# A change to a kernel

A Trainium2 kernel in Tile. Each change is traced through the code before it is run; then its result is given, and at the end why.

## The inputs

From the reference program:

~~~python
D_MODEL = 1024
BATCH = 1
SEQ = 256
DEPTH = 2
N_EVEN = (DEPTH + 1) // 2
N_ODD = DEPTH // 2
D_FF = 2816
N_MOD = 9
EPS = 1e-6
ATT_HEADS = 4
ATT_QK_DIM = 64
ATT_V_DIM = 2 * ATT_QK_DIM
QK_COLS = ATT_HEADS * 2 * ATT_QK_DIM
ATT_WIDTH = ATT_HEADS * ATT_V_DIM
Q_BLOCK = 128
POOL_WINDOWS = (2, 4, 8, 16)
POOL_GROUPS = len(POOL_WINDOWS)
POOL_WIDTH = D_MODEL // 2
POOL_GROUP_DIM = POOL_WIDTH // POOL_GROUPS
AB_IN_WIDTH = 2 * QK_COLS + ATT_WIDTH + POOL_WIDTH
MIX_WIDTH = ATT_WIDTH + POOL_WIDTH
CONV_WIDTH = D_MODEL
CONV_K = 3
DEPTH_2 = 1
ROPE_THETA = 500000.0
NORM_EPS = 1e-6
MLA_HEADS = 8
MLA_NOPE = 64
MLA_ROPE = 32
MLA_V = 64
KV_LORA = 4 * MLA_V
Q_LORA = 3 * KV_LORA
ATTN_Q_BLOCK = 128
MOBA_HEADS = 8
MOBA_HD = 64
MOBA_ROT = MOBA_HD // 4
MOBA_BLOCK = 256
MOBA_TOPK = 3
MOBA_Q_CHUNK = 32
N_GROUPS = 4
EXPERTS_PER_GROUP = 8
N_EXPERTS = N_GROUPS * EXPERTS_PER_GROUP
EXPERT_TOPK = 2
EXPERT_FF = 256
EXPERT_BLOCK = 256
IN_WIDTH = sum(IN_SPLITS)
def setup_inputs(seed=0):
    out = dict(first_inputs(seed))
    for name, value in second_inputs(seed + 1).items():
        if name != "x":
            out[name + "_2"] = value
    return out
def setup_inputs(seed=0):
    import zlib
    import numpy as np
    out = dict(_drawn_inputs(seed))
    spreads = {}
    factors = {'qk_norm_g': 3.026,
     'lambda_q1': 8.0,
     'attn_norm_2': 8.0,
     'q_norm_2': 8.0,
     'kv_norm_2': 8.0,
     'ffn_norm_2': 4.344,
     'b_router_group_2': 7.728,
     'b_router_expert_2': 8.0,
     'final_norm_2': 2.805}
    for name, (base, spread) in spreads.items():
        noise = np.random.default_rng([zlib.crc32(name.encode()), seed]).standard_normal(out[name].shape)
        drawn = base * np.exp(spread * noise) if base else spread * noise
        out[name] = jnp.asarray(drawn.astype(out[name].dtype))
    for name, factor in factors.items():
        out[name] = (out[name] * factor).astype(out[name].dtype)
    return out
~~~

## The kernel

This version passes the check below. Parts that the changes do not touch are left out, as marked.

~~~python
from contextlib import ExitStack
import concourse.bass as bass
import concourse.tile as tile
from concourse import mybir
F32 = mybir.dt.float32
F32R = mybir.dt.float32r
BF16 = mybir.dt.bfloat16
I32 = mybir.dt.int32
AF = mybir.ActivationFunctionType
ALU = mybir.AluOpType
AX = mybir.AxisListType
PSUM = bass.MemoryType.PSUM
P = 128
D = 1024
T = 256
NF = 11
EPS = 1e-6
NRAW = 3
NW = 2
NM8 = 6
CAP = 32
NEG = -1.0e30
BIG = 64.0
VEC = {}
_o = 0
for _n, _w in (("c", 8), ("norm_g", 48), ("b_ada", 144), ("gq", 1), ("gk", 1), ("subln", 1),
               ("pool_scale", 4), ("conv_w", 24), ("attn_norm", 8), ("q_norm", 6), ("kv_norm", 2),
               ("ffn_norm", 8), ("lam", 4), ("br", 36)):
    VEC[_n] = (_o, _w)
    _o += _w
NVEC = _o
CST = {}
_o = 0
for _n, _w in (("ident", 128), ("mask", 128), ("utri", 128), ("iota", 32), ("corr", 64), ("blk", 2)):
    CST[_n] = (_o, _w)
    _o += _w
NCST = _o
class K:
    def __init__(self, tc, A, out, dbg=None):
        self.tc, self.nc, self.A, self.out, self.dbg = tc, tc.nc, A, out, dbg or {}
    def debug(self, name, t):
        if name in self.dbg:
            self.nc.sync.dma_start(self.dbg[name], t)
    def build(self):
        with ExitStack() as ctx:
            tc = self.tc
            e = ctx.enter_context
            self.cp = e(tc.tile_pool(name="cp", bufs=1))
            self.raw = e(tc.tile_pool(name="raw", bufs=NRAW))
            self.wp = e(tc.tile_pool(name="wp", bufs=NW))
            self.rp = e(tc.tile_pool(name="rp", bufs=1))
            self.m8p = e(tc.tile_pool(name="m8p", bufs=NM8))
            self.tp = e(tc.tile_pool(name="tp", bufs=8))
            self.sp = e(tc.tile_pool(name="sp", bufs=3))
            self.pacc = e(tc.tile_pool(name="pacc", bufs=4, space=PSUM))
            self.pgu = e(tc.tile_pool(name="pgu", bufs=3, space=PSUM))
            self.pmi = e(tc.tile_pool(name="pmi", bufs=1, space=PSUM))
            self.body()
    def t1(self, dt=F32):
        return self.tp.tile([P, T], dt, tag="t1", name="t1", bufs=8)
    def t2(self, dt=F32):
        return self.tp.tile([P, 2 * T], dt, tag="t2", name="t2", bufs=4)
    def pp(self):
        return self.tp.tile([P, 768], F32, tag="pp", name="pp", bufs=2)
    def m8(self, dt=F32):
        t = self.m8p.tile([P, 8, T], dt, tag="m8", name="m8")
        return t[:, 0:4, :], t[:, 4:8, :]
    def gap_begin(self, a, b):
        nc = self.nc
        aH = self.m8p.tile([P, 8, T + 2], F32R, tag="m8", name="xaH")
        aL = self.m8p.tile([P, 8, T + 2], F32R, tag="m8", name="xaL")
        nc.scalar.copy(aH[:, :, T:T + 1], b.unsqueeze(2))
        nc.vector.tensor_tensor(aH[:, :, T + 1:T + 2], b.unsqueeze(2), aH[:, :, T:T + 1].bitcast(F32), op=ALU.subtract)
        return {"a": a, "b": b, "aH": aH, "aL": aL}
    def gap_chunk(self, n, k):
        nc = self.nc
        g = n["a"][:, k:k + 1]
        nc.scalar.activation(n["aH"][:, k, :T], self.xT[:, k, :], AF.Copy, scale=g)
        nc.vector.scalar_tensor_tensor(n["aL"][:, k, :T], self.xT[:, k, :], g, n["aH"][:, k, :T].bitcast(F32),
                                       op0=ALU.mult, op1=ALU.subtract)
    def gap_end(self, n, stat):
        ps = self.rstd_rows(stat)
        rb = self.tp.tile([P, T], F32, tag="rb", name="rb", bufs=1)
        self.nc.scalar.copy(rb, ps[:, :T])
        n["rb"] = rb
        n["h"] = self.h_tiles()
        for k in range(8):
            self.h_chunk(k, n["h"], rb, n["a"], n["b"], k >= 2)
    def pair(self, src0, src1, xH, xL, n, ready=None):
        w = [self.split(src0, 8, T), self.split(src1, 8, T)]
        pss = [self.gu(), self.acc(), self.gu(), self.acc()]
        mm = self.nc.tensor.matmul
        for k in range(8):
            if ready is not None and k % 2 == 0:
                ready(k // 2)
            for i in range(4):
                wh, wl = w[i // 2]
                c = slice((i % 2) * P, (i % 2) * P + P)
                mm(pss[i][:, :n], wh[:, k, c], xH[:, k, :n], start=(k == 0), stop=False, skip_group_check=True)
                mm(pss[i][:, :T], wh[:, k, c], xL[:, k, :T], start=False, stop=False, skip_group_check=True)
                mm(pss[i][:, :n], wl[:, k, c], xH[:, k, :n], start=False, stop=(k == 7), skip_group_check=True)
        return pss
    def gap_fin(self, n, ps):
        nc = self.nc
        col = self.small(1, tag="gc")
        nc.vector.tensor_reduce(col, ps[:, T:T + 2], AX.X, ALU.add)
        t = self.t1()
        nc.vector.tensor_tensor(t, ps[:, :T], n["rb"], op=ALU.mult)
        return t, col
    def a4(self, dt=F32):
        return self.tp.tile([P, 4, T], dt, tag="a4", name="a4", bufs=2)
    def small(self, w, dt=F32, tag="s"):
        return self.sp.tile([P, w], dt, tag=f"{tag}{w}", name=f"sm{w}")
    def acc(self):
        return self.pacc.tile([P, 512], F32, tag="acc", name="acc")
    def gu(self):
        return self.pgu.tile([P, 512], F32, tag="gu", name="gu")
    def mi(self):
        return self.pmi.tile([P, 512], F32, tag="mi", name="mi")
    def set_ring(self, raw, wsp):
        self.ring, self.ri, self.wring, self.wi = raw, 0, wsp, 0
    def slot(self):
        kind = self.ring[self.ri % len(self.ring)]
        self.ri += 1
        if kind == "m8":
            return self.m8p.tile([P, 2048], F32, tag="m8", name="raw")
        return self.raw.tile([P, 2048], F32, tag="raw", name="raw")
    def load(self, src, n=2048):
        r = self.slot()
        self.nc.sync.dma_start(r[:, :n], src)
        return r
    def split(self, src, nk, n):
        r = self.load(src, nk * n)
        if self.wring[self.wi % len(self.wring)] == "mix":
            wh = self.rp.tile([P, 2048], F32R, tag="mixH", name="wh")
            wl = self.rp.tile([P, 2048], F32R, tag="mixL", name="wl")
        else:
            wh = self.wp.tile([P, 2048], F32R, tag="wh", name="wh")
            wl = self.wp.tile([P, 2048], F32R, tag="wl", name="wl")
        self.wi += 1
        w = nk * n
        self.nc.scalar.copy(wh[:, :w], r[:, :w])
        self.nc.vector.tensor_tensor(wl[:, :w], r[:, :w], wh[:, :w].bitcast(F32), op=ALU.subtract)
        v = lambda t: t[:, :w].rearrange("p (k n) -> p k n", k=nk)
        return v(wh), v(wl)
    def mm3(self, out, wh, wl, xh, xl, start, stop):
        mm = self.nc.tensor.matmul
        mm(out, wh, xh, start=start, stop=False, skip_group_check=True)
        mm(out, wh, xl, start=False, stop=False, skip_group_check=True)
        mm(out, wl, xh, start=False, stop=stop, skip_group_check=True)
    def v(self, name, i=0, n=None):
        o, w = VEC[name]
        return self.vec[:, o + i:o + i + (w - i if n is None else n)]
    def k(self, name, i=0, n=None):
        o, w = CST[name]
        return self.cst[:, o + i:o + i + (w - i if n is None else n)]
    def mod_col(self, l, i):
        return self.sp.tile([P, 8], F32, tag=f"mod{i}", name="col", bufs=2)
    def bias(self, l, i):
        o = VEC["b_ada"][0] + (l * 9 + i) * 8
        return self.vec[:, o:o + 8]
    def rows_to_col(self, ps, l, i):
        nc = self.nc
        ev = self.t1()
        nc.vector.tensor_copy(ev, ps[:, :T])
        pt = self.gu()
        for h in range(2):
            nc.tensor.transpose(pt[:, h * P:h * P + P], ev[:, h * P:h * P + P], self.ident)
        col = self.mod_col(l, i)
        src = pt[:, :T].rearrange("p (h j z) -> p h j z", h=2, j=4)[:, :, :, 0]
        nc.vector.tensor_tensor(col.rearrange("p (j h) -> p h j", h=2), src, self.bias(l, i).rearrange("p (j h) -> p h j", h=2), op=ALU.add)
        return col
    def gemv_mm(self, l, i, ps):
        nc = self.nc
        for t in range(4):
            g = self.load(self.A["w_ada"][l * 9 + i - 2, t]).rearrange("p (k n) -> p k n", k=2)
            for kk in range(2):
                k = 2 * t + kk
                for j in range(4):
                    nc.tensor.matmul(ps[32 * j:32 * j + 32, :T], self.cpad[:, k, :], g[:, kk, T * j:T * j + T],
                                     start=(k == 0), stop=(k == 7), skip_group_check=True,
                                     tile_position=(0, 32 * j))
            yield
    def gemv_pieces(self, l, i, res):
        ps = self.gu()
        yield from self.gemv_mm(l, i, ps)
        res[(l, i)] = self.rows_to_col(ps, l, i)
    def gemv_steps(self, l, i, res):
        nc = self.nc
        acc = self.tp.tile([P, 1088], F32, tag="u", name="gacc", bufs=2)[:, :D]
# ... lines 191 to 224 left out
    def scale_col(self, l, n, col):
        a = self.sp.tile([P, 8], F32, tag="acol", name="acol", bufs=4)
        self.nc.vector.scalar_tensor_tensor(a, col, 1.0, self.v("norm_g", (l * 3 + n) * 8, 8), op0=ALU.add, op1=ALU.mult)
        return a
    def sq_add(self, src, stat, fold=False, last=False):
        nc = self.nc
        s = self.tp.tile([P, 512], F32, tag="sq", name="sq", bufs=3)
        nc.scalar.activation(s, src, AF.Square)
        if stat and not last:
            nc.gpsimd.tensor_tensor(stat[0][0], stat[0][0], s, op=ALU.add)
        else:
            stat.append([s, 2])
        if fold:
            t = stat[0][0]
            nc.gpsimd.tensor_tensor(t[:, :T], t[:, :T], t[:, T:], op=ALU.add)
            stat[0][1] = 1
    def col_sum(self, stat):
        st = self.mi()
        pieces = [(s, h) for s, hs in stat for h in range(hs)]
        for n, (s, h) in enumerate(pieces):
            for tt in range(2):
                self.nc.tensor.matmul(st[:, tt:tt + 1], s[:, h * T + tt * P:h * T + tt * P + P], self.ones[:, :1],
                                      start=(n == 0 and tt == 0), stop=(n == len(pieces) - 1), skip_group_check=True)
        return st
    def rsqrt(self, st, n, w=2):
        nc = self.nc
        ms = self.small(w)
        nc.vector.tensor_scalar(ms, st, 1.0 / n, EPS, op0=ALU.mult, op1=ALU.add)
        r = self.small(w, tag="r")
        nc.gpsimd.tensor_tensor(r, ms, self.mhalf[:, :w], op=ALU.pow)
        return r
    def bcast(self, rcol, ps=None):
        ps = self.mi() if ps is None else ps
        for tt in range(2):
            self.nc.tensor.transpose(ps[:, tt * P:tt * P + P], rcol[:, tt:tt + 1].to_broadcast([P, P]), self.ident)
        return ps
    def h_tiles(self):
        return (self.rp.tile([P, 8, T], F32R, tag="hH", name="hH"), self.rp.tile([P, 8, T], F32R, tag="hL", name="hL"))
    def rstd_rows(self, stat):
        return self.bcast(self.rsqrt(self.col_sum(stat)[:, :2], D))
    def h_chunk(self, k, h, rb, a, b, pool=False):
        nc = self.nc
        hH, hL = h
        t, f = self.t1(), self.t1()
        (nc.gpsimd if pool else nc.vector).tensor_tensor(t, self.xT[:, k, :], rb[:, :T], op=ALU.mult)
        if k % 2 == 0:
            nc.scalar.activation(hH[:, k, :], t, AF.Identity, bias=b[:, k:k + 1], scale=a[:, k:k + 1])
            nc.vector.tensor_scalar(f, t, a[:, k:k + 1], b[:, k:k + 1], op0=ALU.mult, op1=ALU.add)
        else:
            nc.scalar.activation(f, t, AF.Identity, bias=b[:, k:k + 1], scale=a[:, k:k + 1])
            nc.scalar.copy(hH[:, k, :], f)
        nc.vector.tensor_tensor(hL[:, k, :], f, hH[:, k, :].bitcast(F32), op=ALU.subtract)
    def split_act(self, src, oH, oL):
        nc = self.nc
        nc.scalar.copy(oH, src)
        nc.vector.tensor_tensor(oL, src, oH.bitcast(F32), op=ALU.subtract)
    def add_res(self, d, srcs, g, stat, nxt=None):
        nc = self.nc
        for j in range(2):
            x = self.xT[:, 2 * d + j, :]
            if g is None:
                nc.vector.tensor_tensor(x, srcs[j], x, op=ALU.add)
            else:
                nc.vector.scalar_tensor_tensor(x, srcs[j], g[:, 2 * d + j:2 * d + j + 1], x, op0=ALU.mult, op1=ALU.add)
        self.sq_add(self.xT[:, 2 * d:2 * d + 2, :].rearrange("p a b -> p (a b)"), stat, d == 2, d == 3)
        if nxt is not None:
            for j in range(2):
                self.gap_chunk(nxt, 2 * d + j)
    def ffn(self, l, j, n, steps, count, ready=None):
        nc = self.nc
        hH, hL = n["h"]
        accs = []
        prev = None
        per = [4 * count * (i + 1) // 8 - 4 * count * i // 8 for i in range(8)]
        def down(prev, p, last):
            aH, aL = prev
            wh, wl = self.split(self.A["ffn_wd"][l, j, p], 2, D)
            if p == 0:
                accs.extend(self.acc() for _ in range(4))
            order = ([(f, d) for f in range(2) for d in range(8)] if not last
                     else [(f, d) for d in range(8) for f in range(2)])
            for f, d in order:
                self.mm3(accs[d // 2][:, (d % 2) * T:(d % 2) * T + T], wh[:, f, d * P:d * P + P], wl[:, f, d * P:d * P + P],
                         aH[:, f, :], aL[:, f, :], start=(p == 0 and f == 0 and d % 2 == 0), stop=(last and f == 1))
        for p in range(NF):
            a4 = self.a4(F32R)
            aH, aL = a4[:, 0:2, :], a4[:, 2:4, :]
            if p == 0:
                g, u = self.A["ffn_wg"][l, j, 0], self.A["ffn_wu"][l, j, 0]
                pss = self.pair(g, u, hH, hL, T, ready) if ready else self.pair(g, u, n["aH"], n["aL"], T + 2)
            else:
                gh, gl = self.split(self.A["ffn_wg"][l, j, p], 8, T)
                uh, ul = self.split(self.A["ffn_wu"][l, j, p], 8, T)
            for f in range(2):
                s, a = self.t1(), self.t1()
                if p > 0:
                    ps = self.gu()
                    c = slice(f * P, f * P + P)
                    for z, (wh, wl) in enumerate(((gh, gl), (uh, ul))):
                        for k in range(8):
                            self.mm3(ps[:, z * T:z * T + T], wh[:, k, c], wl[:, k, c], hH[:, k, :], hL[:, k, :],
                                     start=(k == 0 and z == 0), stop=(k == 7))
                    pg, pu = ps[:, :T], ps[:, T:]
                elif ready:
                    pg, pu = pss[f][:, :T], pss[2 + f][:, :T]
                if p == 0 and not ready:
                    tg, cg = self.gap_fin(n, pss[f])
                    nc.scalar.activation(s, tg, AF.Silu, bias=cg[:, 0:1])
                    tu, cu = self.gap_fin(n, pss[2 + f])
                    nc.vector.scalar_tensor_tensor(a, tu, cu[:, 0:1], s, op0=ALU.add, op1=ALU.mult)
                else:
                    nc.scalar.activation(s, pg, AF.Silu)
                    nc.vector.tensor_tensor(a, s, pu, op=ALU.mult)
                self.split_act(a, aH[:, f, :], aL[:, f, :])
            if prev is not None:
                down(prev, p - 1, False)
            prev = (aH, aL)
            if p >= 2:
                for _ in range(per[min(p - 2, len(per) - 1)]):
# ... lines 344 to 348 left out
    def ffn_res(self, accs, g, nxt):
        hg = self.sp.tile([P, 8], F32, tag="hg", name="hg", bufs=2)
        self.nc.vector.tensor_scalar(hg, g, 0.5, None, op0=ALU.mult)
        stat = []
        for d in range(4):
            self.add_res(d, (accs[d][:, :T], accs[d][:, T:]), hg, stat, nxt)
        return stat
    def proj_pieces(self, src, nk, cols, xH, xL, evac):
        wh, wl = self.split(src, nk, cols)
        ps = self.gu()
        for f in range(cols // P):
            for k in range(nk):
                self.mm3(ps[:, f * T:f * T + T], wh[:, k, f * P:f * P + P], wl[:, k, f * P:f * P + P],
                         xH[:, k, :], xL[:, k, :], start=(k == 0 and f == 0), stop=(k == nk - 1))
            if f == cols // P - 1:
                evac(ps)
            yield
    def proj(self, src, nk, cols, xH, xL):
        got = []
        for _ in self.proj_pieces(src, nk, cols, xH, xL, got.append):
            pass
        return got[0]
    def tok_pieces(self, src, nk, cols, xH, xL, evac):
        wh, wl = self.split(src, nk, cols)
        ps = self.gu()
        for tt in range(2):
            c = slice(tt * P, tt * P + P)
            for k in range(nk):
                self.mm3(ps[:, tt * cols:tt * cols + cols], xH[:, k, c], xL[:, k, c], wh[:, k, :], wl[:, k, :],
                         start=(k == 0 and tt == 0), stop=(k == nk - 1))
            if tt == 1:
                evac(ps)
            yield
    def proj_tok(self, src, nk, cols, xH, xL):
        got = []
        for _ in self.tok_pieces(src, nk, cols, xH, xL, got.append):
            pass
        return got[0]
    def outproj(self, name, nk, xH, xL, g, order=None, nxt=None):
        order = list(range(nk)) if order is None else order
        stat = []
        for d in range(4):
            wh, wl = self.split(self.A[name][d], nk, T)
            pss = []
            for f in range(2):
                ps = self.acc()
                for i, k in enumerate(order):
                    self.mm3(ps[:, :T], wh[:, k, f * P:f * P + P], wl[:, k, f * P:f * P + P],
                             xH[:, k, :], xL[:, k, :], start=(i == 0), stop=(i == nk - 1))
                pss.append(ps[:, :T])
            self.add_res(d, pss, g, stat, nxt)
        return stat
    def mixer0(self, n, filler, steps, res):
        nc, A = self.nc, self.A
        hH, hL = n["h"]
        (qg, kr), (vt, sq0), (sq1, dT), (oS, osq) = self.m8(), self.m8(), self.m8(), self.m8()
        sq = (sq0, sq1)
        st = self.mi()
        gqk = self.small(1)
        nc.vector.tensor_tensor(gqk, self.v("gq"), self.v("gk"), op=ALU.mult)
        pss = self.pair(A["w_in_ab"][0], A["w_in_ab"][1], n["aH"], n["aL"], T + 2)
        for i in range(4):
            t, c = self.gap_fin(n, pss[i])
            nc.vector.tensor_scalar(qg[:, i, :], t, c[:, 0:1], gqk[:, 0:1], op0=ALU.add, op1=ALU.mult)
            nc.scalar.activation(sq0[:, i, :], t, AF.Square, bias=c[:, 0:1])
        next(steps, None)
        for i in range(2):
            ps = self.proj(A["w_in_ab"][2 + i], 8, T, hH, hL)
            self.set_ring(["raw", "raw", "m8"], ["w"])
            nc.vector.tensor_copy(kr[:, 2 * i:2 * i + 2, :].rearrange("p a b -> p (a b)"), ps)
            nc.scalar.activation(sq1[:, 2 * i:2 * i + 2, :].rearrange("p a b -> p (a b)"), ps, AF.Square)
            next(steps, None)
        rs = []
        for qk in range(2):
            for tt in range(2):
                for hd in range(4):
                    o = qk * 16 + tt * 8 + hd * 2
                    nc.tensor.matmul(st[:, o:o + 2], sq[qk][:, hd, tt * P:tt * P + P], self.k("blk"),
                                     start=True, stop=True, skip_group_check=True)
            rs.append(self.rsqrt(st[:, qk * 16:qk * 16 + 16], 64, 16))
        for _ in steps:
            pass
        def v_evac(i):
            def f(ps):
                nc.scalar.copy(vt.rearrange("p (t a) b -> p t (a b)", t=2)[:, :, i * T:i * T + T],
                               ps.rearrange("p (t b) -> p t b", t=2))
            return f
        scl = self.small(16, tag="scl")
        nc.vector.tensor_scalar(scl, rs[0], 0.125, None, op0=ALU.mult)
        s4 = scl.rearrange("p (t h c) -> p t h c", t=2, h=4)
        pr = self.small(2)
        lam4 = self.v("lam")
        nc.vector.tensor_tensor(pr, lam4[:, 0:2], lam4[:, 2:4], op=ALU.mult)
        pl = self.mi()
        nc.tensor.matmul(pl[:, :2], self.ones, pr, start=True, stop=True)
# ... lines 444 to 456 left out
        uT = self.tp.tile([P, 4, 272], F32, tag="u", name="uT", bufs=2)
        nc.gpsimd.memset(uT[:, :, 0:16], 0.0)
        mixH = self.rp.tile([P, 8, T], F32R, tag="mixH", name="mixH")
        mixL = self.rp.tile([P, 8, T], F32R, tag="mixL", name="mixL")
        pw = self.t2()
        nc.sync.dma_start(pw, A["pool_w"])
        v3 = vt.rearrange("p (t a) b -> p t (a b)", t=2)
        def u_evac(i):
            def f(ps):
                nc.scalar.copy(uT[:, 2 * i:2 * i + 2, 16:], ps.rearrange("p (a b) -> p a b", a=2))
            return f
        def pool(g):
            cur = uT[:, g, :]
            for i in range(g + 1):
                s = 1 << i
                nx = self.t2()[:, :272]
                nc.gpsimd.memset(nx[:, 0:16], 0.0)
                nc.vector.tensor_tensor(nx[:, 16:], cur[:, 16:], cur[:, 16 - s:272 - s], op=ALU.add)
                cur = nx
            nc.vector.tensor_tensor(cur[:, 16:32], cur[:, 16:32], self.k("corr", g * 16, 16), op=ALU.mult)
            nc.vector.scalar_tensor_tensor(dT[:, g, :], cur[:, 16:], 1.0 / (2 << g), uT[:, g, 16:], op0=ALU.mult, op1=ALU.subtract)
        def pool_mm(g):
            ps = self.gu()
            nc.tensor.matmul(ps[:, :T], pw[:, g * P:g * P + P], dT[:, g, :], start=True, stop=True)
            sc = self.v("pool_scale", g, 1)
            nc.scalar.activation(mixH[:, 4 + g, :], ps[:, :T], AF.Copy, scale=sc)
            nc.vector.scalar_tensor_tensor(mixL[:, 4 + g, :], ps[:, :T], sc, mixH[:, 4 + g, :].bitcast(F32),
                                           op0=ALU.mult, op1=ALU.subtract)
        def pools():
            for g in range(4):
                pool(g)
                pool_mm(g)
            yield
# ... lines 490 to 550 left out
        def chain(*gs):
            for g in gs:
                yield from g
        fill = chain(*(self.tok_pieces(A["w_in_ab"][4 + i], 8, T, hH, hL, v_evac(i)) for i in range(2)),
                     *(self.proj_pieces(A["w_in_ab"][6 + i], 8, T, hH, hL, u_evac(i)) for i in range(2)), pools(),
                     *(self.gemv_pieces(*i, res) for i in filler))
        self.pipeline([head(hd) for hd in range(4)], fill)
# ... lines 558 to 561 left out
    def pipeline(heads, fill):
        live, todo = [], list(heads)
        while live or todo:
            if todo:
                live.append(todo.pop(0))
            live = [h for h in live if next(h, "end") != "end"]
            next(fill, None)
    def mixer1(self, n, steps):
        nc, A = self.nc, self.A
        hH, hL = n["h"]
        o = VEC["conv_w"][0]
        for d in range(4):
            cs = self.t2()
            if d == 0:
                pss = self.pair(A["w_in_c"][4], A["w_in_c"][8], n["aH"], n["aL"], T + 2)
            else:
                pc = self.proj(A["w_in_c"][4 + d], 8, T, hH, hL)
                nc.scalar.copy(cs, pc)
                next(steps, None)
                px = self.proj(A["w_in_c"][8 + d], 8, T, hH, hL)
            next(steps, None)
            vp = self.pp()[:, :516].rearrange("p (a b) -> p a b", a=2)
# ... lines 584 to 593 left out
            for a in range(2):
# ... lines 595 to 600 left out
                ys.append(y)
            pb = self.proj(A["w_in_c"][d], 8, T, hH, hL)
            if d == 0:
                self.wring, self.wi = ["w"], 0
                mixH = self.rp.tile([P, 8, T], F32R, tag="mixH", name="mixH")
                mixL = self.rp.tile([P, 8, T], F32R, tag="mixL", name="mixL")
# ... lines 607 to 613 left out
    def attend(self, hd, q, k, scol, sconst, vt, oH, oL, state):
# ... lines 615 to 626 left out
        nm = self.small(2, tag="nm")
        if scol is None:
            nc.vector.tensor_scalar(nm, mx, -sconst, None, op0=ALU.mult)
        else:
# ... lines 631 to 633 left out
        for tt in range(2):
            n = P * (tt + 1)
            nc.scalar.activation(pb[:, offs[tt]:offs[tt] + n], s[:, offs[tt]:offs[tt] + n], AF.Exp, bias=nm[:, tt:tt + 1],
                                 scale=sconst if scol is None else scol[:, tt:tt + 1], accum_out=sm[:, tt:tt + 1])
        ri = self.small(2, tag="ri")
        nc.vector.reciprocal(ri, sm)
# ... lines 640 to 660 left out
    def block2(self, stat):
        nc, A = self.nc, self.A
        hH, hL = self.h_tiles()
        o = VEC["attn_norm"][0]
        for k in range(8):
            g = self.vec[:, o + k:o + k + 1]
            nc.scalar.activation(hH[:, k, :], self.xT[:, k, :], AF.Copy, scale=g)
            nc.vector.scalar_tensor_tensor(hL[:, k, :], self.xT[:, k, :], g, hH[:, k, :].bitcast(F32), op0=ALU.mult, op1=ALU.subtract)
        rope = self.raw.tile([P, 2048], F32, tag="raw", name="rope")
        nc.sync.dma_start(rope[:, :1024], A["rope"])
        rt = self.a4()
        nc.gpsimd.tensor_copy(rt[:, 0:2, :].rearrange("p a b -> p (a b)"), rope[:, 0:512])
        rcol = self.rsqrt(self.col_sum(stat)[:, :2], D)
        pb = self.bcast(rcol)
        rb = self.tp.tile([P, T], F32, tag="rb", name="rb", bufs=1)
# ... lines 676 to 678 left out
        cqH = self.rp.tile([P, 8, T], F32R, tag="mixH", name="cqH")
        cqL = self.rp.tile([P, 8, T], F32R, tag="mixL", name="cqL")
        def comp(i, norm, H, L, sq):
            ps = self.proj(A["w_in"][i], 8, T, hH, hL)
            for a in range(2):
                g = self.v(norm[0], norm[1] + a, 1)
                nc.scalar.activation(H[:, a, :], ps[:, a * T:a * T + T], AF.Copy, scale=g)
                nc.vector.scalar_tensor_tensor(L[:, a, :], ps[:, a * T:a * T + T], g, H[:, a, :].bitcast(F32), op0=ALU.mult, op1=ALU.subtract)
            self.sq_add(ps, sq)
        def comb(sq, n):
            st = self.col_sum(sq)
            ms = self.small(2)
            r2 = self.small(2, tag="r2")
            nc.vector.tensor_tensor(r2, rcol, rcol, op=ALU.mult)
            nc.vector.scalar_tensor_tensor(ms, st[:, :2], 1.0 / n, r2, op0=ALU.mult, op1=ALU.mult)
            nc.vector.tensor_scalar(ms, ms, EPS, None, op0=ALU.add)
            r = self.small(2, tag="r")
            nc.gpsimd.tensor_tensor(r, ms, self.mhalf[:, :2], op=ALU.pow)
            c = self.sp.tile([P, 2], F32, tag=f"comb{n}", name="comb", bufs=1)
            nc.vector.tensor_tensor(c, r, rcol, op=ALU.mult)
            return c
        m16 = [(i + 16) % 32 for i in range(32)]
        m8 = [i + 8 if i < 8 else i - 8 if i < 16 else i for i in range(32)]
        (qb, kb), (vb, vm) = self.m8(), self.m8()
        def moba(i):
            dst = qb if i < 2 else kb
            ps = self.proj(A["w_in"][4 + i], 8, T, hH, hL)
            x = self.t2()
            nc.scalar.copy(x, ps)
            for a in range(2):
                xa = x[:, a * T:a * T + T]
                s = self.t1()
                nc.vector.stream_shuffle(s, xa, m8)
                nc.vector.tensor_tensor(xa, xa, rt[:, 2, :], op=ALU.mult)
                nc.vector.tensor_tensor(s, s, rt[:, 3, :], op=ALU.mult)
                nc.vector.tensor_tensor(dst[:, 2 * (i % 2) + a, :], xa, s, op=ALU.add)
        sq = []
        for i in range(3):
# ... lines 717 to 723 left out
        combkv = comb(sq2, 256)
        wh, wl = self.split(A["w_in_kr"], 8, 32)
        ps = self.gu()
        for k in range(8):
            self.mm3(ps[0:32, :T], wh[:, k, :], wl[:, k, :], hH[:, k, :], hL[:, k, :], start=(k == 0), stop=(k == 7))
        x = self.t1()
        nc.vector.tensor_tensor(x[0:32], ps[0:32, :T], rb[0:32], op=ALU.mult)
# ... lines 731 to 734 left out
        krope = self.tp.tile([P, T], F32, tag="krope", name="krope", bufs=1)
        nc.vector.tensor_tensor(krope[0:32], x[0:32], s[0:32], op=ALU.add)
        for i in range(2):
            ps = self.proj_tok(A["w_in"][8 + i], 8, T, hH, hL)
            for tt in range(2):
                nc.scalar.activation(vb[:, 2 * tt + i, :], ps[:, tt * T:tt * T + T], AF.Copy, scale=rcol[:, tt:tt + 1])
        pk = self.bcast(combkv)
        rk = self.tp.tile([P, T], F32, tag="rk", name="rk", bufs=1)
        nc.vector.tensor_copy(rk, pk[:, :T])
        scq = self.small(2, tag="scq")
        nc.vector.tensor_scalar(scq, combq, float(96.0 ** -0.5), None, op0=ALU.mult)
        Q, Kt = self.m8(), self.m8()
        def q_evac(i):
            def f(ps):
# ... lines 749 to 763 left out
        def kv():
            wh, wl = self.split(A["w_ukv"], 2, D)
            for i in range(2):
                ps = self.gu()
                for a in range(2):
                    for k in range(2):
                        c = slice((2 * i + a) * P, (2 * i + a) * P + P)
                        self.mm3(ps[:, a * T:a * T + T], wh[:, k, c], wl[:, k, c], ckv[:, k, :], ckv[:, 2 + k, :],
                                 start=(k == 0 and a == 0), stop=(k == 1))
                for a in range(2):
                    for z in range(2):
                        r = slice(64 * z, 64 * z + 64)
                        nc.vector.tensor_tensor(Kt[i][0:64, 2 * a + z, :], ps[r, a * T:a * T + T], rk[r], op=ALU.mult)
                nc.scalar.copy(Kt[i][64:96, :, :], krope[0:32].unsqueeze(1).to_broadcast([32, 4, T]))
            yield
            for tt in range(2):
                ps = self.gu()
                c = slice(tt * P, tt * P + P)
                for k in range(2):
                    self.mm3(ps, ckv[:, k, c], ckv[:, 2 + k, c], wh[:, k, 512:], wl[:, k, 512:], start=(k == 0), stop=(k == 1))
                nc.scalar.activation(vm.rearrange("p (t a) b -> p t (a b)", t=2)[:, tt], ps, AF.Copy, scale=combkv[:, tt:tt + 1])
            yield
        gt = []
        def gate_evac(z, i, j):
            def f(pg):
                if i == 0 and j == 0:
                    gt.extend(self.m8())
                nc.vector.tensor_tensor(gt[2 * z + i][:, 2 * j:2 * j + 2, :], pg.rearrange("p (a b) -> p a b", a=2),
                                        rb.unsqueeze(1).to_broadcast([P, 2, T]), op=ALU.mult)
            return f
        def chain():
            for i in range(3):
                yield from self.proj_pieces(A["w_uq"][i], 6, T, cqH, cqL, q_evac(i))
            yield from kv()
            for z in range(2):
                for i in range(2):
                    for j in range(2):
                        yield from self.proj_pieces(A["w_in"][10 + 4 * z + 2 * i + j], 8, T, hH, hL, gate_evac(z, i, j))
        (obH, obL), (oaH, oaL) = self.m8(F32R), self.m8(F32R)
        v2 = lambda t: t.rearrange("p (t a) b -> p t (a b)", t=2)
        stt = {}
        heads = []
        for hd in range(8):
            r = slice(64 * (hd % 2), 64 * (hd % 2) + 64)
            heads.append(self.attend(hd, qb[r, hd // 2, :], kb[r, hd // 2, :], None, 0.125, v2(vb), obH, obL, stt))
        for hd in range(8):
            heads.append(self.attend(hd, Q[hd // 4][0:96, hd % 4, :], Kt[hd // 4][0:96, hd % 4, :], scq, None, v2(vm), oaH, oaL, stt))
        fill = chain()
        self.pipeline(heads, fill)
        for _ in fill:
            pass
        for g in gt:
            nc.scalar.activation(g, g, AF.Sigmoid)
        mH = self.rp.tile([P, 8, T], F32R, tag="mixH", name="mH")
        mL = self.rp.tile([P, 8, T], F32R, tag="mixL", name="mL")
        for i in range(2):
            for z in range(2):
                wh, wl = self.split(A[("w_o_mla", "w_o_moba")[z]][i], 4, 512)
                xH, xL = ((oaH, oaL), (obH, obL))[z]
                for j in range(2):
                    ps = self.gu()
                    for a in range(2):
                        c = slice((2 * j + a) * P, (2 * j + a) * P + P)
                        for k in range(4):
                            self.mm3(ps[:, a * T:a * T + T], wh[:, k, c], wl[:, k, c], xH[:, k, :], xL[:, k, :],
                                     start=(k == 0 and a == 0), stop=(k == 3))
                    f = lambda t, o: t[:, o:o + 2, :].rearrange("p a b -> p (a b)")
# ... lines 831 to 834 left out
                        nc.vector.tensor_tensor(gb, gb, ps, op=ALU.mult)
                        nc.vector.tensor_tensor(ga, ga, gb, op=ALU.add)
                        d = 2 * i + j
                        self.split_act(ga, f(mH, 2 * d), f(mL, 2 * d))
        return self.outproj("w_out", 8, mH, mL, None)
    def first_index(self, val, mx, n, shape, iota):
        nc = self.nc
        eq = self.sp.tile([P] + shape, F32, tag=f"eq{n}", name="eq", bufs=2)
        nc.vector.tensor_tensor(eq, val, mx.to_broadcast([P] + shape), op=ALU.is_equal)
        c = self.sp.tile([P] + shape, F32, tag=f"cd{n}", name="cd", bufs=2)
        nc.vector.scalar_tensor_tensor(c, eq, -BIG, iota, op0=ALU.mult, op1=ALU.add)
        ix = self.sp.tile([P, 2, 1], F32, tag="ix", name="ix", bufs=2)
        nc.vector.tensor_reduce(ix, c, AX.X, ALU.min)
        oh = self.sp.tile([P] + shape, F32, tag=f"oh{n}", name="oh", bufs=2)
        nc.vector.tensor_tensor(oh, c, ix.to_broadcast([P] + shape), op=ALU.is_equal)
        return oh
    def moe(self, stat):
        nc, tc, A = self.nc, self.tc, self.A
        wr = self.tp.tile([P, 8, 36], F32, tag="wr", name="wr", bufs=1)
        nc.sync.dma_start(wr.rearrange("p a b -> p (a b)"), A["w_router"])
        fbY = self.m8p.tile([P, 2048], F32, tag="m8", name="fbY")
        fb, Y = fbY[:, :D], fbY[:, D:]
        nc.sync.dma_start(fb, A["final_norm"])
        self.exq = {}
        order = [(g, i) for g in range(8) for i in range(12)]
        state = {"n": 0}
        kinds = ["raw"] * NRAW + ["m8"] * (NM8 - 1) + ["hH"] + ["wh", "wl"] * NW
        def fetch(upto):
            while state["n"] < min(upto, len(order)):
                n = state["n"]
                g, i = order[n]
                src = (A["w_exp_gate"][g, i] if i < 4 else A["w_exp_up"][g, i - 4] if i < 8
                       else A["w_exp_down"][g, (i - 8) // 2, (i - 8) % 2])
                kind = kinds[n % len(kinds)]
                if kind == "raw":
                    t = self.raw.tile([P, 2048], F32, tag="raw", name="ex")
                elif kind == "m8":
                    t = self.m8p.tile([P, 2048], F32, tag="m8", name="ex")
                elif kind in ("wh", "wl"):
                    t = self.wp.tile([P, 2048], F32, tag=kind, name="ex")
                else:
                    t = self.rp.tile([P, 2048], F32, tag=kind, name="ex")
                nc.sync.dma_start(t, src)
                self.exq[(g, i)] = t
                state["n"] += 1
        fetch(len(kinds))
        o = VEC["ffn_norm"][0]
        xtok = self.rp.tile([P, 2, D], F32, tag="mixH", name="xtok")
        xres = self.rp.tile([P, 2, D], F32, tag="mixL", name="xres")
        lg = self.mi()
        for k in range(8):
            y = self.t1()
            nc.scalar.activation(y, self.xT[:, k, :], AF.Copy, scale=self.vec[:, o + k:o + k + 1])
            for tt in range(2):
                nc.tensor.matmul(lg[:, tt * 36:tt * 36 + 36], y[:, tt * P:tt * P + P], wr[:, k, :],
                                 start=(k == 0 and tt == 0), stop=(k == 7), skip_group_check=True)
        lgs = self.sp.tile([P, 72], F32, tag="lgs", name="lgs", bufs=1)
        nc.vector.tensor_copy(lgs, lg[:, :72])
        rcol = self.rsqrt(self.col_sum(stat)[:, :2], D)
        L = self.sp.tile([P, 2, 36], F32, tag="L", name="L", bufs=1)
        for tt in range(2):
            nc.vector.scalar_tensor_tensor(L[:, tt, :], lgs[:, tt * 36:tt * 36 + 36], rcol[:, tt:tt + 1], self.v("br"),
                                           op0=ALU.mult, op1=ALU.add)
        for k in range(4):
            ps = self.gu()
            for kk in range(2):
                for tt in range(2):
                    nc.tensor.transpose(ps[:, (tt * 2 + kk) * P:(tt * 2 + kk) * P + P], self.xT[:, 2 * k + kk, tt * P:tt * P + P], self.ident)
            nc.scalar.copy(xtok[:, :, k * T:k * T + T], ps.rearrange("p (t c) -> p t c", t=2))
            nc.vector.tensor_copy(xres[:, :, k * T:k * T + T], ps.rearrange("p (t c) -> p t c", t=2))
        G, E = L[:, :, 0:4], L[:, :, 4:36]
        st = lambda w, tag, b=1: self.sp.tile([P, 2, w], F32, tag=tag, name=tag, bufs=b)
# ... lines 907 to 915 left out
        em = self.sp.tile([P, 2, 8, 4], F32, tag="em", name="em", bufs=1)
# ... lines 917 to 945 left out
        SEL, W = st(32, "SEL"), st(32, "W")
# ... lines 947 to 951 left out
        selb = self.sp.tile([P, 2, 32], BF16, tag="selb", name="selb", bufs=1)
# ... lines 953 to 973 left out
        def prep(g):
            R = self.t2()
# ... lines 976 to 979 left out
            SR = R[:, T:]
            SW = self.t1()
# ... lines 982 to 1003 left out
        for g in range(8):
            swt, xg = nxt
            if g < 7:
                nxt = prep(g + 1)
            fetch(12 * (g + 1) + len(kinds))
            ps = self.gu()
            for z in range(2):
# ... lines 1011 to 1040 left out
        for tt in range(2):
# ... lines 1042 to 1050 left out
            for h in range(2):
                z = xres[:, tt, 512 * h:512 * h + 512]
                nc.vector.scalar_tensor_tensor(z, z, r[:, 0:1], fb[:, 512 * h:512 * h + 512], op0=ALU.mult, op1=ALU.mult)
                nc.sync.dma_start(self.out[tt * P:tt * P + P, 512 * h:512 * h + 512], z)
    def overflow(self, mxi, rank, W, rcol, xres):
        nc, tc, A = self.nc, self.tc, self.A
        n = nc.values_load(mxi[0:1, 0:1], min_val=0, max_val=T, skip_runtime_bounds_check_because="a count of tokens")
        with tc.If(n > CAP):
            wov = self.sp.tile([P, 2, 32], F32, tag="wov", name="wov", bufs=1)
# ... lines 1060 to 1066 left out
            for ex in range(32):
# ... lines 1068 to 1070 left out
                for z, nm in enumerate(("w_exp_gate", "w_exp_up")):
                    w = self.rp.tile([P, 8, T], F32, tag="hL", name="ow")
                    for kp in range(4):
                        nc.sync.dma_start(w[:, 2 * kp:2 * kp + 2, :].rearrange("p a b -> p (a b)"), A[nm][g, kp][:, e * 512:e * 512 + 512])
                    pz = (ps, ps2)[z]
                    for f in range(2):
# ... lines 1077 to 1082 left out
                w = self.rp.tile([P, 8, T], F32, tag="hL", name="ow").rearrange("p a b -> p (a b)")
                for f in range(2):
                    for h in range(2):
                        nc.sync.dma_start(w[:, f * D + h * 512:f * D + h * 512 + 512], A["w_exp_down"][g, f, h][:, e * 512:e * 512 + 512])
                for tt in range(2):
                    for h in range(2):
                        py = self.acc()
                        for f in range(2):
                            nc.tensor.matmul(py, a[:, f * T + tt * P:f * T + tt * P + P], w[:, f * D + h * 512:f * D + h * 512 + 512],
                                             start=(f == 0), stop=(f == 1))
                        xs = xres[:, tt, h * 512:h * 512 + 512]
                        nc.vector.scalar_tensor_tensor(xs, py, wov[:, tt, ex:ex + 1], xs, op0=ALU.mult, op1=ALU.add)
    def body(self):
        nc, A = self.nc, self.A
        self.vec = self.cp.tile([P, NVEC], F32, name="vec")
        self.cst = self.cp.tile([P, NCST], F32, name="cst")
        nc.sync.dma_start(self.vec, A["vecs"])
        nc.sync.dma_start(self.cst, A["cst"])
        self.xT = self.cp.tile([P, 8, T], F32, name="xT")
        nc.sync.dma_start(self.xT.rearrange("p a b -> p (a b)"), A["x"])
        self.ident = self.k("ident")
        self.ones = self.cp.tile([P, P], F32, name="ones")
        nc.vector.memset(self.ones, 1.0)
        self.mhalf = self.cp.tile([P, 32], F32, name="mhalf")
        nc.vector.memset(self.mhalf, -0.5)
        bt = self.cp.tile([P, 4, P], BF16, name="bt")
        self.identb, self.maskb, self.utrib, self.onesb = (bt[:, i, :] for i in range(4))
        for i, s in enumerate((self.k("ident"), self.k("mask"), self.k("utri"), self.ones)):
            nc.vector.tensor_copy(bt[:, i, :], s)
        self.cpad = self.cp.tile([P, 8, 32], F32, name="cpad")
        nc.vector.memset(self.cpad, 0.0)
        nc.scalar.activation(self.cpad[:, :, 0], self.v("c"), AF.Silu)
        ffn_ring = (["raw", "m8", "m8"] * 3, ["w", "w", "mix"])
        self.set_ring(*ffn_ring)
        stat = []
        for d in range(4):
            self.sq_add(self.xT[:, 2 * d:2 * d + 2, :].rearrange("p a b -> p (a b)"), stat)
        m = {(0, 0): self.mod_col(0, 0), (0, 1): self.mod_col(0, 1)}
        a0 = self.sp.tile([P, 8], F32, tag="acol", name="acol", bufs=4)
        rb = self.rstd_rows(stat)
        h = self.h_tiles()
        def ready(q):
            for i in (1, 0):
                self.first_cols(i, q, m[(0, i)])
            c = slice(2 * q, 2 * q + 2)
            nc.vector.scalar_tensor_tensor(a0[:, c], m[(0, 1)][:, c], 1.0, self.v("norm_g", 2 * q, 2), op0=ALU.add, op1=ALU.mult)
            for k in (2 * q, 2 * q + 1):
                self.h_chunk(k, h, rb, a0, m[(0, 0)])
        def steps(*ids):
            for i in ids:
                yield from self.gemv_steps(*i, m)
        plan = [[(0, 2), (0, 3), (0, 4), (0, 5)], [], [(0, 8), (1, 0), (1, 1), (1, 2)],
                [(1, 3), (1, 4), (1, 5), (1, 6)], [], [(1, 8)]]
        begin = lambda l, i: self.gap_begin(self.scale_col(l, i, m[(l, 3 * i + 1)]), m[(l, 3 * i)])
        n = {"h": h}
        for l in range(2):
            accs = self.ffn(l, 0, n, steps(*plan[3 * l]), len(plan[3 * l]), ready if l == 0 else None)
            if l == 0:
                self.set_ring(["raw"], ["w", "w", "mix"])
            n = begin(l, 1)
            self.gap_end(n, self.ffn_res(accs, m[(l, 2)], n))
            self.debug(f"x{l}a", self.xT)
            if l == 1:
                self.set_ring(*ffn_ring)
            if l == 0:
                mh, ml = self.mixer0(n, [(0, 7)], self.gemv_pieces(0, 6, m), m)
# ... lines 1149 to 1153 left out
            self.debug(f"x{l}b", self.xT)
            self.set_ring(*ffn_ring)
            accs = self.ffn(l, 1, n, steps(*plan[3 * l + 2]), len(plan[3 * l + 2]))
            n = begin(1, 0) if l == 0 else None
# ... lines 1158 to 1160 left out
            self.debug(f"x{l}c", self.xT)
        self.set_ring(["raw"], ["w"])
        stat = self.block2(stat)
        self.debug("x2", self.xT)
        self.moe(stat)
def _layout(i):
    import numpy as np
    f = np.float32
    def kp(w):
        w = np.asarray(w)
        s = w.shape
        return np.swapaxes(w.reshape(s[:-2] + (s[-2] // P, P, s[-1])), -3, -2)
    def grans(w, n):
        w = kp(w)
        k = w.shape[1]
        return w.reshape(P, k, -1, n).transpose(2, 0, 1, 3).reshape(-1, P, k * n)
    def cols(v):
        v = np.asarray(v)
        return v.reshape(-1, P).T
# ... lines 1180 to 1215 left out
    def put(n, a):
        b, w = VEC[n]
        vec[:a.shape[0], b:b + w] = a
# ... lines 1219 to 1236 left out
    def putc(n, a):
        b, w = CST[n]
        cst[:, b:b + w] = a
# ... lines 1240 to 1248 left out
    def tables(rot):
        half = rot // 2
        inv = np.power(f(500000.0), -np.arange(half, dtype=f) / f(half)).astype(f)
        ang = np.arange(T, dtype=f)[:, None] * inv[None, :]
        return np.cos(ang).astype(f).T, np.sin(ang).astype(f).T
    c, s = tables(32)
    C1, S1 = np.tile(np.concatenate([c, c]), (4, 1)), np.tile(np.concatenate([-s, s]), (4, 1))
    c, s = tables(16)
    C2 = np.tile(np.concatenate([c, c, np.ones((48, T), f)]), (2, 1))
    S2 = np.tile(np.concatenate([-s, s, np.zeros((48, T), f)]), (2, 1))
    o["rope"] = np.concatenate([C1, S1, C2, S2], 1)
    return {k: np.ascontiguousarray(a) for k, a in o.items()}
def kernel(**inputs):
    import concourse.bacc as _bacc
    import concourse.tile as _tile
    from concourse import mybir as _mybir
    from concourse.bass_utils import run_bass_kernel_spmd as _run
    nc = _bacc.Bacc("TRN2", target_bir_lowering=False, num_devices=1)
    arrays, A = {}, {}
    for name, a in _layout(inputs).items():
        arrays[f"in_{name}_dram"] = a
        A[name] = nc.dram_tensor(f"in_{name}_dram", a.shape, _mybir.dt.from_np(a.dtype), kind="ExternalInput").ap()
    out = nc.dram_tensor("out_0_dram", (T, D), F32, kind="ExternalOutput").ap()
# ... lines 1272 to 1276 left out
~~~

## The check

Each version is built for the chip and then run in the instruction-level simulator with its race detector on. The run must end, and the outputs must be finite and agree with the reference within bounds. A version can fail by a data race, a semaphore race, a deadlock, NaN or inf, wrong values, a read of memory that it has not written, or a refusal by the build. The simulator fills memory that was never written with NaN and refuses most reads of bytes that still belong to an earlier tile. Tile gives a tile its slot at its first write; tiles of one tag take their slots in the order in which the code first writes them, while other ready work may be reordered; a deadlock over slots is found when the kernel is built.

## Change 1, to the kernel above

~~~diff
--- before.py
+++ after.py
@@ -17,7 +17,7 @@
 EPS = 1e-6
 NRAW = 3
 NW = 2
-NM8 = 6
+NM8 = 4
 CAP = 32
 NEG = -1.0e30
 BIG = 64.0
@@ -38,6 +38,7 @@
 class K:
     def __init__(self, tc, A, out, dbg=None):
         self.tc, self.nc, self.A, self.out, self.dbg = tc, tc.nc, A, out, dbg or {}
+        self.last_dma = None
     def debug(self, name, t):
         if name in self.dbg:
             self.nc.sync.dma_start(self.dbg[name], t)
@@ -67,8 +68,8 @@
         return t[:, 0:4, :], t[:, 4:8, :]
     def gap_begin(self, a, b):
         nc = self.nc
-        aH = self.m8p.tile([P, 8, T + 2], F32R, tag="m8", name="xaH")
-        aL = self.m8p.tile([P, 8, T + 2], F32R, tag="m8", name="xaL")
+        aH = self.rp.tile([P, 8, T + 2], F32R, tag="xaH", name="xaH")
+        aL = self.rp.tile([P, 8, T + 2], F32R, tag="xaL", name="xaL")
         nc.scalar.copy(aH[:, :, T:T + 1], b.unsqueeze(2))
         nc.vector.tensor_tensor(aH[:, :, T + 1:T + 2], b.unsqueeze(2), aH[:, :, T:T + 1].bitcast(F32), op=ALU.subtract)
         return {"a": a, "b": b, "aH": aH, "aL": aL}
@@ -127,8 +128,14 @@
         return self.raw.tile([P, 2048], F32, tag="raw", name="raw")
     def load(self, src, n=2048):
         r = self.slot()
-        self.nc.sync.dma_start(r[:, :n], src)
+        self.dma(r[:, :n], src)
         return r
+    def dma(self, dst, src):
+        d = self.nc.sync.dma_start(dst, src)
+        if self.last_dma is not None:
+            self.tc.add_manual_dep(self.last_dma, d.ins.name, mybir.DependencyInfo(
+                mybir.DependencyClass.NoSync, mybir.DependencyReason.DATA), reason="loads in order")
+        self.last_dma = d.ins
     def split(self, src, nk, n):
         r = self.load(src, nk * n)
         if self.wring[self.wi % len(self.wring)] == "mix":
@@ -414,7 +421,7 @@
         next(steps, None)
         for i in range(2):
             ps = self.proj(A["w_in_ab"][2 + i], 8, T, hH, hL)
-            self.set_ring(["raw", "raw", "m8"], ["w"])
+            self.wring, self.wi = ["w"], 0
             nc.vector.tensor_copy(kr[:, 2 * i:2 * i + 2, :].rearrange("p a b -> p (a b)"), ps)
             nc.scalar.activation(sq1[:, 2 * i:2 * i + 2, :].rearrange("p a b -> p (a b)"), ps, AF.Square)
             next(steps, None)
@@ -799,7 +806,8 @@
                 for i in range(2):
                     for j in range(2):
                         yield from self.proj_pieces(A["w_in"][10 + 4 * z + 2 * i + j], 8, T, hH, hL, gate_evac(z, i, j))
-        (obH, obL), (oaH, oaL) = self.m8(F32R), self.m8(F32R)
+        ox = [self.rp.tile([P, 8, T + 2], F32R, tag=t, name="o") for t in ("xaH", "xaL")]
+        (obH, obL), (oaH, oaL) = ((t[:, 0:4, :T], t[:, 4:8, :T]) for t in ox)
         v2 = lambda t: t.rearrange("p (t a) b -> p t (a b)", t=2)
         stt = {}
         heads = []
@@ -858,7 +866,7 @@
         self.exq = {}
         order = [(g, i) for g in range(8) for i in range(12)]
         state = {"n": 0}
-        kinds = ["raw"] * NRAW + ["m8"] * (NM8 - 1) + ["hH"] + ["wh", "wl"] * NW
+        kinds = ["raw"] * NRAW + ["m8"] * (NM8 - 1) + ["hH"] + ["wh", "wl"] * NW + ["xaH", "xaL"]
         def fetch(upto):
             while state["n"] < min(upto, len(order)):
                 n = state["n"]
@@ -874,7 +882,7 @@
                     t = self.wp.tile([P, 2048], F32, tag=kind, name="ex")
                 else:
                     t = self.rp.tile([P, 2048], F32, tag=kind, name="ex")
-                nc.sync.dma_start(t, src)
+                self.dma(t, src)
                 self.exq[(g, i)] = t
                 state["n"] += 1
         fetch(len(kinds))
@@ -1112,7 +1120,7 @@
         self.cpad = self.cp.tile([P, 8, 32], F32, name="cpad")
         nc.vector.memset(self.cpad, 0.0)
         nc.scalar.activation(self.cpad[:, :, 0], self.v("c"), AF.Silu)
-        ffn_ring = (["raw", "m8", "m8"] * 3, ["w", "w", "mix"])
+        ffn_ring = (["raw"] * NRAW + ["m8"] * NM8, ["w", "w", "mix"])
         self.set_ring(*ffn_ring)
         stat = []
         for d in range(4):
~~~

### Trace

1. The diff, hunk by hunk.
- `NM8` 6 → 4: pool `m8p`, tag "m8", has four slots.
- `self.last_dma = None`: Python state only.
- `gap_begin`: `aH`, `aL` ([P, 8, 258] F32R) move from "m8" to `rp` tags "xaH", "xaL", one slot each.
- `load` goes through `dma`, which adds a NoSync edge from each load on the sync queue to the next.
- `mixer0`: the raw ring is no longer reset to raw, raw, m8; only `wring` is set.
- `block2`: `obH/obL`, `oaH/oaL` move to "xaH", "xaL", as `[:, 0:4, :T]` and `[:, 4:8, :T]` views.
- `moe`: `kinds` gains "xaH", "xaL".
- `fetch` uses `dma`.
- `ffn_ring`: three raw, then four m8.

2. Space per partition. Before: six m8 slots sized by [8, 258] fp32, 6 × 8256 = 49536 bytes. After: the largest m8 tile is 8192 bytes, 4 × 8192 = 32768, plus 2 × 8256 = 16512, total 49280. The footprint shrinks by 256 bytes.

3. "xaH"/"xaL" in the gaps. Can a new `gap_begin` need the slot while the old pair is still to be read? The last readers are the matmuls of `pair(..., n["aH"], n["aL"], T + 2)`, at p == 0 of `ffn` or at the head of a mixer; `gap_fin` reads only `ps` and `n["rb"]`. The next `begin(...)` comes after that `ffn` or mixer, so every reader precedes the next first write `nc.scalar.copy(aH[:, :, T:T + 1], ...)`. One slot per tag is enough.

4. m8 count in `mixer0`. The ring at entry is `set_ring(["raw"], ["w", "w", "mix"])`, and with the reset removed it stays ["raw"], so no load takes an m8 slot. The tiles are (qg, kr), (vt, sq0), (sq1, dT), (oS, osq): four tiles in four slots. The FFN's m8 raw tiles are released after their reads in `split` or the gemv code. The assignment `self.wring, self.wi = ["w"], 0` keeps the earlier weight behaviour, so "mixH"/"mixL" stay free for `mixH`. This fits exactly; `head` is left out.

5. FFN ring. `slot()` cycles seven entries: loads 0–2 raw, 3–6 m8, 7–9 raw. Each raw tile is read by `split` or the gemv code written right after its load. Load 7 needs the slot of load 0, whose readers come earlier in the code. The NoSync chain points only forward in code order, so it cannot close a cycle where every slot's readers precede the next taker. `gemv_steps` and `first_cols` are partly left out. In `mixer1` the ring includes m8 and the printed lines hold no long-lived m8 tile.

6. m8 count in `block2`. Ring ["raw"], so no loads. Tiles in code order:
- A = (qb, kb), B = (vb, vm): first written in `moba` and the `proj_tok` loop.
- Q0, Q1 from `Q, Kt = self.m8(), self.m8()`: each `m8()` returns two halves, so Q is one tile C and Kt is one tile D.
- `gt.extend(self.m8())` under `i == 0 and j == 0`: tile E for z = 0, tile F for z = 1.

That is six tiles. Before the change the two o tiles made eight in six slots; now six share four. E and F each need a released slot.

7. When E and F are first written. `pipeline` runs one round per head start, steps each live head, then calls `next(fill)` once. The pieces of `fill` are:
- w_uq: `cols // P` = 2 yields each, three granules, pieces 1–6.
- `kv()`: pieces 7–8.
- gate projections, 2 pieces each, evac on the second. z=0, i=0, j=0 is pieces 9–10, so E is first written in round 10. The four z=0 projections take pieces 9–16. z=1, i=0, j=0 is pieces 17–18, so F is first written in round 18 if the pipeline is still running then, otherwise in `for _ in fill`.

8. Slot for E. MoBA heads start in rounds 1–8 and read qb, kb in A. The last, head 7, starts in round 8. A's readers are the score matmuls, whose place in `attend` is left out. Any release of A does not depend on E. In the old code the live set at round 10 was A, B, C, D, ob and possibly oa, which is already six, so E took A's slot there as well. The count of free slots around E is unchanged or nearly so.

9. Slot for F. Live tiles now: B, C, D, E. E lives until `for g in gt: nc.scalar.activation(g, g, AF.Sigmoid)` and beyond. B holds vm, read by the last MLA head's PV matmuls. C and D are read by the MLA score matmuls; head 15 starts in round 16. F's write is `nc.vector.tensor_tensor(gt[2]...)` in round 18 or later and needs C or D released. Those readers are score matmuls with `scq`, which do not consume gt. The gate PSUM tile holds one of three "gu" slots until F's write. In the old code the live set was B, C, D, E, ob, oa, all six slots, with ob and oa living until the w_o loop. So F needed the same release of B, C or D. Arithmetic: six minus two long-lived equals four, which matches the new count, apart from the time before oa's first write, when the old code had one spare slot.

10. That difference. oa is first written at an MLA head's last stage; head 8 starts in round 9. With several stages per head, oa's first write probably falls after round 10. Old code at round 10: A, B, C, D, ob, so E had a free sixth slot, which corrects step 8. The new code makes E wait for A's release. Head 7's reads of qb, kb come at its start, round 8 by the argument order q, k → scores, before round 10 in code order, unless `attend` reads them three stages late. These lines are left out; scores are needed before `mx` and the Exp, which supports an early read.

11. The o views. `obH = t[:, 0:4, :T]` has row step 258 elements, 4-byte aligned for F32R. The reads `xH[:, k, :]` in `mm3` are [P, 256] contiguous slices, legal moving operands. The writes in `attend` are left out; a merge of the two free dims there would not fit a padded row. Columns T..T+1 are never read. The earlier users of the tags finish in the last `ffn`, since `n` is None after l = 1.

12. `moe` ring. `kinds` has 3 + 3 + 1 + 4 + 2 = 13 entries, as before (3 + 5 + 1 + 4). fbY holds one m8 slot, leaving three. "xaH"/"xaL" fall into the `else` branch, `rp.tile([P, 2048], tag=kind)`, 8192 ≤ 8256 bytes. Load n reuses the slot of n − 13, as before. In trip g = 0, `fetch(25)` issues loads 13–24 ahead of group 0's matmuls in code; each waits on readers of loads 0–11, which need only earlier loads. In trip 7, `min(upto, 96)` caps it. The chain follows n, so load n never waits on a later load. The first xaH load waits for the w_o matmuls, all earlier. `overflow` uses plain `dma_start`, so no manual edge enters the `tc.If` block.

13. Weighing. No certain fault appears in the printed lines. The possible ones, in order: a slot deadlock for E in `block2`, then a refusal of a strided o view in the unprinted `attend`. The riskiest new access is the first write of gt[0] in round 10 into A's slot. It is closed by `live.append(todo.pop(0))` starting head 7 in round 8, two rounds earlier. The forecast is a pass.

Verdict before the run: it passes the check (chance of passing: 66 in 100).

### Result

The version deadlocked.

~~~text
DeadlockException: Deadlock detected!
  line 1280, in kernel: with _tile.TileContext(nc) as tc:
~~~

## Trying a fix

The message names only a deadlock; line 1280 is the kernel's `with _tile.TileContext(nc) as tc:`, where scheduling happens on exit, so it names no tile. The likely fault is the direction of the edge in `dma`. In `add_manual_dep(from_inst, to_inst.name, ...)` the first instruction depends on the named one, as with `issue_after`, whose edges run from the later instructions to the earlier one. The change passes `self.last_dma` first and `d.ins.name` second, so each load waits for the next. In `ffn_ring`, load 7 wants the raw slot of load 0 and waits for that tile's readers, while load 0 waits through loads 1 to 6 for load 7: a cycle. The repair must make the new load depend on the previous one. Every chained load passes through `dma`, so this is the only place.

~~~diff
--- before.py
+++ after.py
@@ -134,5 +134,5 @@
         d = self.nc.sync.dma_start(dst, src)
         if self.last_dma is not None:
-            self.tc.add_manual_dep(self.last_dma, d.ins.name, mybir.DependencyInfo(
+            self.tc.add_manual_dep(d.ins, self.last_dma.name, mybir.DependencyInfo(
                 mybir.DependencyClass.NoSync, mybir.DependencyReason.DATA), reason="loads in order")
         self.last_dma = d.ins
~~~

With the arguments exchanged, load 7 follows load 6 and waits only for the readers of load 0, all earlier in the code. In `moe`, load n waits for load n - 1 and the readers of load n - 13. No slot or byte is added. The risk is that the call has the other convention, or that the four m8 slots hide a second deadlock in `block2`, or the padded o views fail in `attend`. The printed counts favour a pass. Chance of passing: 76 in 100.

The patched version passed the check.

The pass confirms the direction: with the new load as first argument, the build finds a schedule. The patched version was not run on a chip. The patch cures the fault and keeps the change whole: four m8 slots, the new ring and the chained loads. It gives up nothing that the change set out to do, and `dma` is the one printed place that adds a manual edge. The run does not show at which load the scheduler stopped.

## Why change 1 failed

The rule is that the first argument of `add_manual_dep` is made to follow the instruction named second. The printed code does not define the call; the two runs, which differ only in this order, bear the rule out. By the check's rule that tiles of one tag are first written in code order, even two neighbouring raw loads chained backwards already contradict each other. Before the change the slots were reused too, but no manual edge tied the loads.

On a chip. The build stops while the instructions are being ordered, so no program exists and nothing reaches a chip.

The trace in hindsight. Step 5 went wrong: "The NoSync chain points only forward in code order, so it cannot close a cycle". Step 1's words, "from each load on the sync queue to the next", fit the arguments of the call but leave open which end waits. Step 12 repeated the wrong reading: "load n never waits on a later load". The direction was assumed from the call's shape and never tested. Walking step 5's own ring under the reverse reading would have shown a certain deadlock, and that risk belonged first in step 13, whose "No certain fault appears in the printed lines" was false.

Step 13 ranked a slot deadlock for E in `block2` and a refusal of a strided o view instead. The patched version keeps `NM8 = 4` and those views and passes, so neither is a fault. The counts hold on recount: 49536 against 49280 bytes, 13 kinds, rounds 10 and 18.

To carry over. When a change adds a manual ordering edge between instructions that reuse pool slots, establish which argument of `add_manual_dep` is the one that waits; here it is the first. Then walk the chain to the first slot reuse, since a chain running against code order deadlocks there at the latest.
